# Conditioned transformer block: recurrent and attention mixing, then product-key routed experts

A Trainium2 kernel in Tile, and a series of changes to it. Each change is traced through the code, then its result is given.

The kernel projects a normalised, modulated input through streamed weights. Each streamed float32 weight and each activation it meets is split into a high and a low float32r part, and `mm3` adds three products into one PSUM bank. A Python-side `Clock` interleaves a filler generator (the projections) with spawned generators such as `rwkv`, `route` and `gates`, and so fixes the order in which instructions are traced. Pools with a few slots per tag hold the tiles; a slot is handed on when the last reader of its tile is done. After mixing, `route` picks 16 key pairs per head and token, `gates` turns them into a gate table in `g_d`, and experts are combined densely for 320 tokens and by gathered rows for the rest.

## The inputs

The reference program's inputs, by name, type and shape:

~~~text
x: float32 [1, 512, 2048]
c: float32 [1, 2048]
w_ada: float32 [1, 2048, 12288]
b_ada: float32 [1, 12288]
norm_mix_w: float32 [1, 2048]
w_in: float32 [1, 2048, 7624]
fox_q_norm_w: float32 [1, 128]
fox_k_norm_w: float32 [1, 128]
fox_f_bias: float32 [1, 8]
rwkv_mu: float32 [1, 3520]
rwkv_w0: float32 [1, 1024]
rwkv_w_up: float32 [1, 96, 1024]
rwkv_a0: float32 [1, 1024]
rwkv_a_up: float32 [1, 96, 1024]
rwkv_g_up: float32 [1, 256, 1024]
rwkv_k_k: float32 [1, 1024]
rwkv_k_a: float32 [1, 1024]
rwkv_r_k: float32 [1, 16, 64]
rwkv_ln_w: float32 [1, 1024]
rwkv_ln_b: float32 [1, 1024]
w_out: float32 [1, 2048, 2048]
norm_ffn_w: float32 [1, 2048]
peer_w_query: float32 [1, 2048, 2048]
peer_sub_keys: float32 [1, 8, 2, 128, 128]
peer_u: float32 [1, 16384, 2048]
peer_v: float32 [1, 16384, 2048]
~~~

## The kernel

This version passes the check below. Parts that the changes do not touch are left out, as marked.

~~~python
from contextlib import ExitStack
import concourse.bass as bass
import concourse.tile as tile
from concourse import mybir
from concourse.masks import make_identity
from concourse._compat import with_exitstack
F32 = mybir.dt.float32
F32R = mybir.dt.float32r
U32 = mybir.dt.uint32
I32 = mybir.dt.int32
AF = mybir.ActivationFunctionType
ALU = mybir.AluOpType
AX = mybir.AxisListType
PSUM = bass.MemoryType.PSUM
DRAM = bass.MemoryType.DRAM
P = 128
T = 512
D = 2048
NK = D // P
NFB = 8
CH = 32
NT = T // P
PRE = 3
SOLVE = 15.6
NW = 23
EXP_M05 = 0.6065306597126334
@with_exitstack
def block_kernel(ctx: ExitStack, tc: tile.TileContext, I: dict, O: dict, dbg=None):
    nc = tc.nc
    dbg = dbg or {}
    V, S, G, PE = nc.vector, nc.scalar, nc.gpsimd, nc.tensor
    const = ctx.enter_context(tc.tile_pool(name="const", bufs=1))
    dram = ctx.enter_context(tc.tile_pool(name="dram", bufs=1, space=DRAM))
    ident = const.tile([P, P], F32, name="ident")
    make_identity(nc, ident)
    ones = const.tile([P, P], F32, name="ones")
    G.memset(ones, 1.0)
    cvals = const.tile([P, 4], F32, name="cvals")
# ... lines 39 to 43 left out
    mhalf = const.tile([P, NT], F32, name="mhalf")
    G.memset(mhalf, -0.5)
    mod = const.tile([P, 6, NK], F32, name="mod")
    nw = const.tile([P, 2, NK], F32, name="nw")
    nc.sync.dma_start(nw, I["nw"])
    c16 = const.tile([P, NK], F32, name="c16")
    nc.sync.dma_start(c16, I["c16"])
    ba = const.tile([P, 96], F32, name="ba")
    nc.sync.dma_start(ba, I["bada"])
    mus = const.tile([P, 28], F32, name="mus")
    nc.sync.dma_start(mus, I["mu"])
    rwp = const.tile([P, 8, 8], F32, name="rwp")
    nc.sync.dma_start(rwp, I["rwp"])
    foxp = const.tile([P, 4], F32, name="foxp")
    nc.sync.dma_start(foxp, I["foxp"])
    ymix_d = dram.tile([NK, P, T], F32, name="ymix_d")
    x1_d = dram.tile([NK, P, T], F32, name="x1_d")
    bigp = ExitStack()
    p_h = bigp.enter_context(tc.tile_pool(name="p_h", bufs=1))
    hh = p_h.tile([P, NK, T], F32R, name="hh")
    hl = p_h.tile([P, NK, T], F32R, name="hl")
    p_w = bigp.enter_context(tc.tile_pool(name="p_w", bufs=1))
    adp = ExitStack()
    p_ad = adp.enter_context(tc.tile_pool(name="p_ad", bufs=1, side="right"))
    ps_pj = bigp.enter_context(tc.tile_pool(name="ps_pj", bufs=2, space=PSUM, reuse_waits="tile"))
    ps = bigp.enter_context(tc.tile_pool(name="psx", bufs=4, space=PSUM, reuse_waits="tile"))
    psc = bigp.enter_context(tc.tile_pool(name="psc", bufs=1, space=PSUM, reuse_waits="tile"))
    def bank(name):
        return ps.tile([P, T], F32, tag="g", name=name)
    def pbank(tag, name):
        return psc.tile([P, T], F32, tag=tag, name=name)
    def pjbank(name):
        return ps_pj.tile([P, T], F32, tag="pj", name=name)
    HK = NK // 2
    more = []
    def load_w(src, tag):
        strm.n_raw += 1
        pool, t_, b_ = (more[0], "raw+", 2) if more and strm.n_raw % 5 < 2 else (p_w, "raw", 3)
        raw = pool.tile([P, HK, P], F32, tag=t_, name=tag + "raw", bufs=b_)
        nc.sync.dma_start(raw, src)
        return raw, tag
    def split_raw(raw, tag):
        wh = p_w.tile([P, HK, P], F32R, tag="wh", name=tag + "h", bufs=3)
        wl = p_w.tile([P, HK, P], F32R, tag="wl", name=tag + "l", bufs=3)
        S.copy(wh, raw)
        V.tensor_tensor(wl, raw, wh.bitcast(F32), op=ALU.subtract)
        return wh, wl
    def mm3(ps, ah, al, bh, bl, first, last):
        PE.matmul(ps, ah, bh, start=first, stop=False)
        PE.matmul(ps, ah, bl, start=False, stop=False)
        PE.matmul(ps, al, bh, start=False, stop=last)
    class Stream:
        SPLIT = 3
        def __init__(self, units):
            self.units, self.raw, self.split, self.at, self.part = units, [], [], 0, []
            self.n_raw, self.load, self.bufs = 0, 5, 3
        def ahead(self, load=None):
            n = len(self.units)
            while len(self.raw) < min(self.at + (load or self.load), n):
                if len(self.raw) >= len(self.split) + self.bufs:
                    self.split.append(split_raw(*self.raw[len(self.split)]))
                self.raw.append(load_w(*self.units[len(self.raw)]))
            while len(self.split) < min(self.at + self.SPLIT, len(self.raw)):
                self.split.append(split_raw(*self.raw[len(self.split)]))
        def next(self):
            self.ahead()
            w, self.split[self.at] = self.split[self.at], None
            self.at += 1
            return w
        def half(self, ps, a, n=T):
            wh, wl = self.next()
            for k in range(HK):
                kk = a * HK + k
                mm3(ps[:, :n], wh[:, k, :], wl[:, k, :], hh[:, kk, :n], hl[:, kk, :n], kk == 0, kk == NK - 1)
                yield 0.65 * n / T, 0.0
        def project(self, tag, n=T):
            x = pjbank(tag + "ps")
            for a in range(2):
                yield from self.half(x, a, n)
            return x
        def outer(self, out, ks, need=None):
            for k in ks:
                while need is not None and k not in need:
                    yield 0.3, 0.0
                for x in out:
                    if not self.part:
                        wh, wl = self.next()
                        self.part = [(wh[:, i, :], wl[:, i, :]) for i in range(HK)]
                    mm3(x, *self.part.pop(0), hh[:, k, :], hl[:, k, :], k == 0, k == NK - 1)
                    yield 0.65, 0.0
    def halves(src, tag):
        return [(src[:, a * HK:(a + 1) * HK, :], f"{tag}_{a}") for a in range(2)]
    def drain(gen):
        while True:
            try:
                next(gen)
            except StopIteration as e:
                return e.value
    class Clock:
        def __init__(self):
            self.now, self.gens, self.n, self.v = 0.0, [], 0, 0.0
        def dve(self, cost):
            self.v = max(self.v, self.now) + cost
            return self.v - self.now
        def spawn(self, gen, prio=0, delay=0.0):
            self.gens.append([self.now + delay, prio, self.n, gen])
            self.n += 1
        def run(self, filler):
            live = True
            while live or self.gens:
                due = [g for g in self.gens if g[0] <= self.now]
                if due:
                    g = min(due, key=lambda g: g[1:3])
                    r = next(g[3], None)
                    if r is None:
                        self.gens.remove(g)
                    else:
                        self.now += r[0]
                        g[0] = self.now + r[1]
                elif live:
                    r = next(filler, None)
                    if r is None:
                        live = False
                    else:
                        self.now += r[0]
                else:
                    self.now = min(g[0] for g in self.gens)
    def table_set(name):
        return tc.issue_after(tc.keep_in_program_order(S.preload_act_table_set(name)).ins)
    def split_h(k, h):
        S.copy(hh[:, k, :], h)
        V.tensor_tensor(hl[:, k, :], h, hh[:, k, :].bitcast(F32), op=ALU.subtract)
    class Norm:
        def __init__(self, pool, tag):
            self.pool, self.tag, self.ps = pool, tag, bank(tag + "ss")
        def add(self, sq, first, last):
            for t in range(NT):
                PE.matmul(self.ps[:, t:t + 1], sq[:, t * P:(t + 1) * P], ones[:, 0:1], start=(first and t == 0),
                          stop=(last and t == NT - 1))
        def rstd(self):
            rc = self.pool.tile([P, 2, NT], F32, name=self.tag + "rc")
            V.tensor_scalar(rc[:, 0, :], self.ps[:, :NT], 1.0 / D, 1e-6, op0=ALU.mult, op1=ALU.add)
            G.tensor_tensor(rc[:, 1, :], rc[:, 0, :], mhalf, op=ALU.pow)
            yield
            dg = self.pool.tile([P, NT, P], F32, name=self.tag + "dg")
            for t in range(NT):
                V.tensor_scalar(dg[:, t, :], ident, rc[:, 1, t:t + 1], None, op0=ALU.mult)
            rs = bank(self.tag + "rs")
            PE.matmul(rs, ones, dg.rearrange("p t f -> p (t f)"), start=True, stop=True)
            return rs
    rq = [("R", i, j) for i in range(1, 8) for j in range(3)]
    fq = [("F", h, i) for h in range(8) for i in range(4)]
    NE = P
    ND = 320
    HB = T - P - ND
    TG = 32
    NTG = ND // TG
    GG = 4
    GB = 8
    NG = NE // GB
    NB = 11
    wix = {"R": lambda a, b: 4 + 3 * a + b, "F": lambda a, b: 28 + 4 * a + b}
    units = [(I["win0"][i], f"win0_{i}") for i in range(14)]
    later = []
    for w, ng in (("wout", 4), ("wq", 4)):
        later += [(I[w + "0"][i], f"{w}0_{i}") for i in range(2 * ng)]
        later += [u for n in range(ng, NK) for u in halves(I[w][n], f"{w}{n}")]
    plan = []
    for e in range(NB):
        later += halves(I["uT"][e], f"u{e}")
    for g in range(NG + 1):
        for b in range(GB):
            if g < NG:
                if g * GB + b >= NB:
                    later += halves(I["uT"][g * GB + b], f"u{g * GB + b}")
                plan.append(("s", g * GB + b))
            if g:
                for d in (2 * b, 2 * b + 1):
# ... lines 222 to 225 left out
    with ExitStack() as x0:
        x0.enter_context(tc.manual_schedule(engines={mybir.EngineType.DVE, mybir.EngineType.PE}))
        p0 = x0.enter_context(tc.tile_pool(name="ph0", bufs=1, reuse_waits="tile"))
        KD, WB = 14, 11
        sg = p0.tile([P, NK], F32, name="sg")
# ... lines 231 to 233 left out
        xt = p0.tile([P, NK, T], F32, name="xt")
        def ada_load(jj):
            w = []
            for a in (7, 0, 1, 2, 3, 4, 5, 6):
                w.append(p0.tile([P, 2, T], F32, tag="wada", name=f"wada{jj}{a}", bufs=WB))
                nc.sync.dma_start(w[-1], I["wada"][jj, :, a * 2:(a + 1) * 2, :])
            return w[1:] + w[:1]
        def ada_part(jj, w, acc):
            for k in range(KD, NK):
# ... lines 243 to 245 left out
                else:
                    pr = p0.tile([P, T], F32, tag="prd", name=f"prd{jj}{k}", bufs=2)
# ... lines 248 to 259 left out
        def ada_sum(jj, acc):
            for m in (1, 0):
                for a in range(2):
                    n = m * 16 + 2 * jj + a
                    cs = slice((2 * m + a) * P, (2 * m + a + 1) * P)
                    PE.matmul(psm[:, n:n + 1], acc[:, cs], ones[:, 0:1], start=True, stop=True)
        def ada_mod(jj):
            for m in (1, 0):
                n = m * 16 + 2 * jj
                V.tensor_tensor(mod.rearrange("p m k -> p (m k)")[:, n:n + 2], psm[:, n:n + 2], ba[:, n:n + 2],
                                op=ALU.add)
        def first_h(k):
            wm = p0.tile([P, 1], F32, tag="wm", name=f"wm{k}", bufs=2)
            V.scalar_tensor_tensor(wm, mod[:, 1, k:k + 1], 1.0, nw[:, 0, k:k + 1], op0=ALU.add, op1=ALU.mult)
            xn = xt[:, k, :]
            V.tensor_mul(xn, xn, rs)
            S.activation(xn, xn, AF.Identity, bias=mod[:, 0, k:k + 1], scale=wm)
            S.copy(hh[:, k, :], xn)
            G.tensor_tensor(hl[:, k, :], xn, hh[:, k, :].bitcast(F32), op=ALU.subtract)
            if "h" in dbg:
                nc.sync.dma_start(dbg["h"][k], xn)
# ... lines 281 to 285 left out
        accs = lambda jj: [p0.tile([P, T], F32, tag=f"acc{i}", name=f"acc{jj}{i}", bufs=2) for i in range(3)]
        norm = Norm(p0, "n1")
        xs = [p0.tile([P, T], F32, tag=f"acc{i}", name=f"n1x{i}", bufs=2) for i in range(2)]
        for k in range(NK):
            x = xs[k] if k < 2 else p0.tile([P, T], F32, tag=("prd", "acc2")[k % 2], name=f"n1sq{k}", bufs=2)
# ... lines 291 to 303 left out
        rs = p0.tile([P, T], F32, name="rs")
# ... lines 305 to 322 left out
    def ada_late(pool, pace):
        steps = [(n, a) for n in range(32, 96, 2) for a in range(0, NK, 2)]
        def load(n, a):
            w = pool.tile([P, 2, 2 * P], F32, tag="ada", name=f"wadl{n}_{a}", bufs=2)
            nc.sync.dma_start(w, I["wada2"][n // 2 - 16, :, a:a + 2, :])
            return w
        w, prev = load(*steps[0]), None
        for i, (n, a) in enumerate(steps):
            nxt = load(*steps[i + 1]) if i + 1 < len(steps) else None
            if a == 0:
                acc = pool.tile([P, 2 * P], F32, tag="adacc", name=f"accl{n}", bufs=2)
# ... lines 334 to 348 left out
    def ada_sum(n, acc):
        psa = (bank(f"psa{n}") if done["h"] else pbank("pu", f"psa{n}"))[:, 0:2]
        for j in range(2):
            PE.matmul(psa[:, j:j + 1], acc[:, j * P:(j + 1) * P], ones[:, 0:1], start=True, stop=True)
        V.tensor_tensor(mod[:, n // NK, n % NK:n % NK + 2], psa, ba[:, n:n + 2], op=ALU.add)
        done["ada"] = n + 2
    with ExitStack() as mx:
        pc = mx.enter_context(tc.tile_pool(name="pc", bufs=1))
        p1 = mx.enter_context(tc.tile_pool(name="p1", bufs=1, reuse_waits="tile"))
        bones = pc.tile([P, P], F32R, name="bones")
        cen = pc.tile([P, P], F32R, name="cen")
        mask = pc.tile([P, 2, P], F32, name="mask")
# ... lines 361 to 366 left out
        rmask = pc.tile([P, T], F32, name="rmask")
        V.memset(rmask, 1.0)
        V.memset(rmask.rearrange("p (c s) -> p c s", s=CH)[:, :, 0:1], 0.0)
        zid = pc.tile([P, CH, 8], F32, name="zid")
# ... lines 371 to 376 left out
        st = [pc.tile([P, P], F32, name=f"st{i}") for i in range(2)]
        for x in st:
            G.memset(x, 0.0)
        zb = pc.tile([P, 2, NT, P], F32, name="zb")
        G.memset(zb, 0.0)
        omu = pc.tile([P, 28], F32, name="omu")
        V.tensor_scalar(omu, mus, -1.0, 1.0, op0=ALU.mult, op1=ALU.add)
        rwc = pc.tile([P, NFB], F32, name="rwc")
        V.tensor_scalar(rwc, rwp[:, :, 3], -1.0, 1.0, op0=ALU.mult, op1=ALU.add)
        V.tensor_mul(foxp[:, 3:4], foxp[:, 0:1], foxp[:, 1:2])
        md = dram.tile([2, 32, CH, CH], F32, name="md")
        zd = dram.tile([2, 32, CH, CH], F32, name="zd")
        ncum_d = dram.tile([8, T], F32, name="ncum_d")
        def shift(psrc, dst, bi, np_=P):
            tmp = p1.tile([P, T], F32, tag="w", name=f"sh{bi}", bufs=NW)
            V.memset(tmp[:, 0:1], 0.0)
            S.activation(tmp[:np_, 1:T], psrc[:np_, 0:T - 1], AF.Copy, scale=mus[:np_, bi:bi + 1])
            V.scalar_tensor_tensor(dst[:np_], psrc[:np_], omu[:np_, bi:bi + 1], tmp[:np_], op0=ALU.mult, op1=ALU.add)
        tw = pc.tile([P, T], F32, name="tw")
        adz = pc.tile([P, T], F32, name="adz")
        sgd = pc.tile([P, 2, T], F32, name="sgd")
        def t2(name):
            return p1.tile([P, T], F32, tag="w", name=name, bufs=NW)
# ... lines 400 to 406 left out
        def parts(x, name, hi=None, lo=None):
            hi, lo = hi or t2(name + "h"), lo or t2(name + "l")
            S.copy(hi.bitcast(F32R), x)
            G.tensor_tensor(lo.bitcast(F32R), x, hi, op=ALU.subtract)
            return hi.bitcast(F32R), lo.bitcast(F32R)
        def by_exact(out, w, ab):
            for i, x in enumerate(ab):
                PE.matmul(out, w, x, start=(i == 0), stop=(i == 1))
# ... lines 415 to 441 left out
        def emit(k, y):
            if "ymix" in dbg:
                nc.sync.dma_start(dbg["ymix"][k], y)
            if done["h"]:
                split_h(k, y)
                placed.add(k)
            else:
                nc.sync.dma_start(ymix_d[k], y)
                ready.add(k)
        def place(k):
            while k not in ready:
                if k in placed:
                    return
                yield 0.0, 1.0
            y = t2(f"ym{k}")
            nc.sync.dma_start(y, ymix_d[k])
            split_h(k, y)
            placed.add(k)
            yield 0.0, 0.0
        def rwkv(fb, r, k, v):
            n = str(fb)
            par = lambda i: rwp[:, fb, i:i + 1]
            up = p1.tile([P, 4, P], F32, tag="up", name="up" + n, bufs=2)
# ... lines 465 to 496 left out
            ar = p1.tile([P, 2, T], F32, tag="ar", name="ar" + n, bufs=2)
# ... lines 498 to 500 left out
            pend = p1.tile([P, T // CH, 1], F32, tag="pend", name="pend" + n, bufs=2)
# ... lines 502 to 517 left out
            qk = p1.tile([P, NT, 2, P], F32, tag="qk", name="qk" + n)
            qb = p1.tile([P, NT, 2, P], F32, tag="qb", name="qb" + n)
# ... lines 520 to 522 left out
            def transposed(i, src):
                tok[i] = t2(f"tok{i}" + n).rearrange("p (t f) -> p t f", f=P)
                b0 = bank(f"tr{i}" + n)
                for t in range(NT):
                    PE.transpose(b0[:, t * P:(t + 1) * P], src[:, t * P:(t + 1) * P], ident)
                S.copy(tok[i], b0.rearrange("p (t f) -> p t f", f=P))
            def gram(i, u, dst):
# ... lines 530 to 537 left out
                for h in range(2):
                    bv = bs[h].rearrange("p (u w t) -> p u w t", u=2, w=2)
                    mn = p1.tile([P, 2, P], F32, tag="mn", name=f"mn{i}{u}{h}s" + n, bufs=3)
# ... lines 541 to 553 left out
            mnc = p1.tile([P, 2, NT, CH], F32, tag="mnc", name="mnc" + n)
# ... lines 555 to 560 left out
            msys = p1.tile([P, CH, CH], F32, tag="msys", name="msys" + n)
# ... lines 562 to 568 left out
            zz = p1.tile([P, CH, 8], F32, tag="zz", name="zz" + n)
# ... lines 570 to 588 left out
            for s_ in range(CH - 2, -1, -1):
                m = CH - s_
                pr = p1.tile([P, 8, CH], F32, tag="pr", name=f"pr{s_}" + n)
                V.tensor_tensor(pr[:, :, :m], zz[:, s_:, :].rearrange("p t j -> p j t"),
                                msys[:, s_:s_ + 1, s_:].to_broadcast([P, 8, m]), op=ALU.mult)
                V.tensor_reduce(zz[:, s_, :], pr[:, :, :m], axis=AX.X, op=ALU.add)
                if s_ % 4 == 3:
                    yield 0.0, 2.11
# ... lines 597 to 605 left out
            transposed(2, bkb[1])
            yield 0.25, SOLVE
            done["z"] = fb
            b0 = bank("uh" + n)
            b1 = bank("ah" + n)
            for t in range(NT):
                for h in range(2):
                    cs = slice((2 * t + h) * 64, (2 * t + h + 1) * 64)
                    PE.matmul(b0[:, cs], z[:, h, t, :], xx[:, cs], start=True, stop=True)
            for t in range(NT):
                for h in range(2):
                    PE.matmul(b1[h * 64:(h + 1) * 64, t * P:(t + 1) * P], tok[0][:, t, h * 64:(h + 1) * 64],
                              z[:, h, t, :], start=True, stop=True)
            uh = t2("uh" + n)
            S.copy(uh, b0)
            aht = t2("aht" + n)
            V.tensor_copy(aht, b1)
            yield 2.6, 0.78
            by = bank("y" + n)
            for c_ in range(T // CH):
                t, q = divmod(c_, 4)
                qs = slice(q * 32, (q + 1) * 32)
                us = slice(t * P, (t + 1) * P)
                cs = slice(c_ * CH, (c_ + 1) * CH)
                so, sn = st[c_ % 2], st[(c_ + 1) % 2]
                last = c_ + 1 == T // CH
                if c_:
                    pw = pbank("pw", f"pw{c_}" + n)[:, :P]
                    PE.matmul(pw, aht[:, us], so, start=True, stop=True)
                    V.tensor_tensor(uh[qs, us], uh[qs, us], pw[qs], op=ALU.add)
                else:
                    for h in range(2):
                        G.memset(so[h * 64:h * 64 + 64, h * 64:h * 64 + 64], 0.0)
                yield 0.21, 0.55
                if not last:
                    pu = pbank("pu", f"pu{c_}" + n)[:, :64]
                    for h in range(2):
                        hs = slice(h * 64, h * 64 + 64)
                        PE.matmul(pu[hs], tok[2][qs, t, hs], tok[3][qs, t, hs], start=True, stop=False)
                    for h in range(2):
                        hs = slice(h * 64, h * 64 + 64)
                        PE.matmul(pu[hs], tok[1][qs, t, hs], uh[qs, t * P + h * 64:t * P + h * 64 + 64],
                                  start=False, stop=True)
                    for h in range(2):
                        hs = slice(h * 64, h * 64 + 64)
                        V.scalar_tensor_tensor(sn[hs, hs], so[hs, hs], pend[hs, c_, :], pu[hs],
                                               op0=ALU.mult, op1=ALU.add)
                if q == 3:
                    PE.matmul(by[:, cs], so, ar[:, 1, cs], start=False, stop=False)
                    for h in range(2):
                        hs = slice(h * 64, h * 64 + 64)
                        PE.matmul(by[hs, us], tok[3][:, t, hs], qk[:, t, h, :], start=False, stop=False)
                    for h in range(2):
                        hs = slice(h * 64, h * 64 + 64)
                        PE.matmul(by[hs, us], uh[:, t * P + h * 64:t * P + h * 64 + 64], qb[:, t, h, :],
                                  start=False, stop=True)
                else:
                    PE.matmul(by[:, cs], so, ar[:, 1, cs], start=(q == 0), stop=False)
                yield (1.2 if q == 3 else 0.5), 0.25
            done["chain"] = fb
            y, yh = t2("y" + n), t2("yh" + n)
            S.copy(yh.bitcast(F32R), by)
            V.tensor_tensor(y.bitcast(F32R), by, yh, op=ALU.subtract)
            yield 0.0, 1.0
            b0 = bank("yc" + n)
            by_exact(b0, cen, (yh.bitcast(F32R), y.bitcast(F32R)))
            yc = t2("ycs" + n)
            S.copy(yc, b0)
            y2 = t2("y2" + n)
            S.activation(y2, b0, AF.Square)
# ... lines 676 to 693 left out
        def rstd(ss, n, scale):
            m = p1.tile([P, 2, NT], F32, tag="rq", name="rq" + n, bufs=2)
            x, y = (m[:, i, :] for i in range(2))
            V.tensor_scalar(x, ss, scale, 1e-6, op0=ALU.mult, op1=ALU.add)
            G.tensor_tensor(y, x, mhalf, op=ALU.pow)
            return y
# ... lines 700 to 712 left out
        def fox_k(hd, pj):
# ... lines 714 to 720 left out
            ss = p1.tile([P, NT], F32, tag="kss", name="kss" + n, bufs=1)
# ... lines 722 to 748 left out
        def fox_g(hd, pj):
# ... lines 750 to 757 left out
            pt = p1.tile([P, 10, P], F32, tag="pt", name="pt" + n)
            off = [0, 4, 7, 9]
            def attend(i):
                L = (i + 1) * P
# ... lines 762 to 767 left out
                m = p1.tile([P, 4], F32, tag="m", name=f"m{i}" + n, bufs=2)
# ... lines 769 to 799 left out
        def fill():
            ck.spawn(ada_late(p_ad, 3.6), 2)
            rkv = [t2(x + "0") for x in "rkv"]
            for b in range(3):
                shift(first[b], rkv[b], 4 + 8 * b)
            for i in range(4):
                lora_post(i, first[3 + i])
            ck.spawn(rwkv(0, *rkv), 0)
            plan = []
            def decide():
                if not rq and not fq:
                    return
                r = rq and (rq[0][2] or done["z"] >= rq[0][1] - 2 or not fq)
                plan.append((rq if r else fq).pop(0))
                o, a, b = plan[-1]
                strm.units += halves(I["win"][wix[o](a, b)], f"w{o}{a}{b}")
                if not rq and not fq:
                    strm.units += later
            for _ in range(2):
                decide()
            while plan:
                o, a, b = plan.pop(0)
                decide()
                ps_ = yield from strm.project(f"w{o}{a}{b}")
                if o == "R":
                    if b == 0:
                        rkv = []
                    z_ = t2(f"{'rkv'[b]}{a}")
                    shift(ps_, z_, 4 + 8 * b + a)
                    rkv.append(z_)
                    if b == 2:
                        ck.spawn(rwkv(a, *rkv), 0)
                else:
                    ck.spawn((fox_q, fox_k, fox_v, fox_g)[b](a, ps_), 1)
            done["h"] = True
            while done["ada"] < 48:
                yield 0.3, 0.0
            for k in range(NK):
                ck.spawn(place(k), 3)
            wo.extend([pjbank("wo0ps"), pjbank("wo1ps"), pbank("pw", "wo2ps"), pbank("pu", "wo3ps")])
            yield from strm.outer(wo, range(NK), placed)
        ck.run(fill())
    g_d = dram.tile([NTG, P, NE, TG], F32, name="g_d")
    def blocks(out, tag):
        yield from out
        for n in range(len(out), NK):
            r = yield from strm.project(f"{tag}{n}")
            yield r
    p_t = bigp.enter_context(tc.tile_pool(name="p_t", bufs=1, reuse_waits="tile"))
    SL = (P, HB)
    h2t = [p_t.tile([P, D], F32, name=f"h2t{i}") for i in range(2)]
    idx = [p_t.tile([P, SL[i]], I32, name=f"idx{i}") for i in range(2)]
    gat = [p_t.tile([P, SL[i]], F32, name=f"gat{i}") for i in range(2)]
    with ExitStack() as ox:
        po = ox.enter_context(tc.tile_pool(name="po", bufs=1, reuse_waits="tile"))
        x1 = po.tile([P, NK, T], F32, name="x1")
        norm = Norm(po, "n2")
        sq = {}
        def evac():
            n = 0
            for pj in blocks(wo, "wo"):
# ... lines 861 to 863 left out
                xr = po.tile([P, T], F32, tag="xr", name=f"xr{n}", bufs=2)
                nc.sync.dma_start(xr, I["xT"][:, n, :])
                V.scalar_tensor_tensor(x1[:, n, :], pj, mod[:, 2, n:n + 1], xr, op0=ALU.mult, op1=ALU.add)
                sq[n] = po.tile([P, T], F32, tag="sq", name=f"n2sq{n}", bufs=3)
# ... lines 868 to 878 left out
        wm2 = po.tile([P, NK], F32, name="wm2")
        V.scalar_tensor_tensor(wm2, mod[:, 4, :], 1.0, nw[:, 1, :], op0=ALU.add, op1=ALU.mult)
        for k in range(NK):
# ... lines 882 to 887 left out
            if "h2" in dbg:
                nc.sync.dma_start(dbg["h2"][k], xn)
        wq = [pjbank("wq0ps"), pjbank("wq1ps"), pbank("pw", "wq2ps"), pbank("pu", "wq3ps")]
        drain(strm.outer(wq, range(NK)))
        xd = po.tile([P, NK, 2, HB], F32, name="xd")
        V.tensor_copy(xd, x1[:, :, None, ND:ND + HB].to_broadcast([P, NK, 2, HB]))
        for i in range(2):
            for k in range(0, NK, 4):
                bt = bank(f"h2t{i}{k}")
                for m in range(4):
                    src = xd[:, k + m].rearrange("p a t -> p (a t)") if i else x1[:, k + m, T - P:]
                    PE.transpose(bt[:, m * P:(m + 1) * P], src, ident)
                S.copy(h2t[i][:, k * P:(k + 4) * P], bt)
        if "x1" in dbg:
            nc.sync.dma_start(dbg["x1"], x1_d)
    p_a = bigp.enter_context(tc.tile_pool(name="p_a", bufs=1, reuse_waits="tile"))
    act = {}
    def scores(e):
        ps = yield from strm.project(f"u{e}", ND)
        act[e] = p_a.tile([P, ND], F32, tag="at", name=f"at{e}", bufs=NB)
        S.activation(act[e], ps[:, :ND], AF.Gelu)
    with ExitStack() as rx:
        pr = rx.enter_context(tc.tile_pool(name="pr", bufs=1, reuse_waits="tile"))
        iota = pr.tile([P, P], F32, name="iota")
        G.iota(iota, pattern=[[1, P]], base=0, channel_multiplier=0, allow_small_or_imprecise_dtypes=True)
        sel = pr.tile([P, 3, NT, P], F32, name="sel")
        NEG = -3e38
        rr = ExitStack()
        px = rr.enter_context(tc.tile_pool(name="px", bufs=1, side="right", reuse_waits="tile"))
        done["route"] = done["sc"] = 0
        def route(n, pj, tops):
            h, p_ = divmod(n, 2)
            tv, ti = tops
            while done["sc"] < n - 1:
                yield 0.0, 0.5
            sk = px.tile([P, P], F32, tag="sk", name=f"sk{n}", bufs=2)
            nc.sync.dma_start(sk, I["sk"][n])
            qs = px.tile([P, T], F32, tag="qs", name=f"qs{n}", bufs=3)
            S.copy(qs, pj)
            yield 0.0, 1.0
            b0 = bank(f"sc{n}")
            for t in range(NT):
                PE.matmul(b0[:, t * P:(t + 1) * P], qs[:, t * P:(t + 1) * P], sk, start=True, stop=True)
            sc = px.tile([P, NT, P], F32, tag="sc", name=f"scs{n}", bufs=3)
            S.copy(sc.rearrange("p t k -> p (t k)"), b0)
            yield 0.85, 1.0
            for t in range(NT):
                V.max(tv[:, p_, t, 0:8], sc[:, t, :])
                V.max_index(ti[:, p_, t, 0:8], tv[:, p_, t, 0:8], sc[:, t, :])
                s2 = px.tile([P, 256], F32, tag="s2", name=f"s2{n}{t}", bufs=2)
                V.match_replace(s2[:, :P], tv[:, p_, t, 0:8], sc[:, t, :], NEG)
                V.max(tv[:, p_, t, 8:16], s2[:, :P])
                V.max_index(ti[:, p_, t, 8:16], tv[:, p_, t, 8:16], s2[:, :P])
                yield 0.0, ck.dve(1.05)
            done["sc"] += 1
            if not p_:
                done["route"] += 1
                return
            bv = px.tile([P, NT, 16], F32, tag="bv", name=f"bv{h}", bufs=2)
            bi = px.tile([P, 3, NT, 16], U32, tag="bi", name=f"bi{h}", bufs=2)
            for t in range(NT):
                cd = px.tile([P, 16, 16], F32, tag="cd", name=f"cd{h}{t}", bufs=2)
                V.tensor_tensor(cd, tv[:, 0, t, :, None].to_broadcast([P, 16, 16]),
                                tv[:, 1, t, None, :].to_broadcast([P, 16, 16]), op=ALU.add)
                cf = cd.rearrange("p a b -> p (a b)")
                V.max(bv[:, t, 0:8], cf)
                V.max_index(bi[:, 0, t, 0:8], bv[:, t, 0:8], cf)
                s2 = px.tile([P, 256], F32, tag="s2", name=f"c2{h}{t}", bufs=2)
                V.match_replace(s2, bv[:, t, 0:8], cf, NEG)
                V.max(bv[:, t, 8:16], s2)
                V.max_index(bi[:, 0, t, 8:16], bv[:, t, 8:16], s2)
                yield 0.0, ck.dve(2.05)
            V.tensor_scalar(bi[:, 1], bi[:, 0], 4, None, op0=ALU.logical_shift_right)
            V.tensor_scalar(bi[:, 2], bi[:, 0], 15, None, op0=ALU.bitwise_and)
            bf = px.tile([P, 2, NT * 16], F32, tag="bf", name=f"bf{h}", bufs=2)
            V.tensor_copy(bf, bi[:, 1:3].rearrange("p a t s -> p a (t s)"))
            tf = px.tile([P, 2, NT, 16], F32, tag="tf", name=f"tf{h}", bufs=2)
            V.tensor_copy(tf, ti)
            gx = sel[:, 2, :, h * 16:(h + 1) * 16]
            V.tensor_tensor(gx, bv, bv[:, :, 0:1].to_broadcast([P, NT, 16]), op=ALU.subtract)
            eqs = []
            for q_ in range(2):
                eq = px.tile([P, NT, 16, 16], F32, tag="eq", name=f"eq{h}{q_}", bufs=2)
                V.tensor_tensor(eq.rearrange("p t s a -> p (t s) a"),
                                bf[:, q_, :, None].to_broadcast([P, NT * 16, 16]),
                                iota[:, None, :16].to_broadcast([P, NT * 16, 16]), op=ALU.is_equal)
                eqs.append(eq)
            yield 0.0, ck.dve(3.0) + 0.5
            S.activation(gx, gx, AF.Exp)
            for q_ in range(2):
                V.tensor_tensor(eqs[q_], eqs[q_], tf[:, q_, :, None, :].to_broadcast([P, NT, 16, 16]), op=ALU.mult)
            yield 0.0, ck.dve(2.4)
            gs = px.tile([P, NT, 1], F32, tag="gs", name=f"gs{h}", bufs=2)
            V.tensor_reduce(gs[:, :, 0], gx, axis=AX.X, op=ALU.add)
            V.reciprocal(gs, gs)
            V.tensor_tensor(gx, gx, gs.to_broadcast([P, NT, 16]), op=ALU.mult)
            for q_ in range(2):
                V.tensor_reduce(sel[:, q_, :, h * 16:(h + 1) * 16], eqs[q_], axis=AX.X, op=ALU.add)
            ck.dve(2.6)
            done["route"] += 1
        NTD = (ND + P - 1) // P
        selT = pr.tile([P, 3, NTD * P], F32, name="selT")
        def gates():
            while done["route"] < NK:
                yield 0.0, 1.0
            rr.close()
            pg = rx.enter_context(tc.tile_pool(name="pg", bufs=1, side="right", reuse_waits="tile"))
            fi = pr.tile([P, 2, P], F32, name="fi")
            fb = pr.tile([P, 2, HB], F32, name="fb")
            V.scalar_tensor_tensor(fi, sel[:, 0, NT - 2:, :], float(P), sel[:, 1, NT - 2:, :],
                                   op0=ALU.mult, op1=ALU.add)
            nc.sync.dma_start(fb[:HB, 0, :], fi[HB:, 0, :HB])
            nc.sync.dma_start(fb[:HB, 1, :], sel[HB:, 2, NT - 2, :HB])
            V.tensor_copy(fb[HB:, 0, :], fi[HB:, 0, HB:])
            V.tensor_copy(fb[HB:, 1, :], sel[HB:, 2, NT - 2, HB:])
            V.tensor_copy(idx[0], fi[:, 1, :])
            V.tensor_copy(gat[0], sel[:, 2, NT - 1, :])
            for i in range(3):
                b0 = bank(f"st{i}")
                for t in range(NTD):
                    PE.transpose(b0[:, t * P:(t + 1) * P], sel[:, i, t, :], ident)
                S.copy(selT[:, i, :], b0[:, :NTD * P])
            V.tensor_copy(idx[1], fb[:, 0, :])
            V.tensor_copy(gat[1], fb[:, 1, :])
            yield 0.6, 1.0
            def quad(i, t0):
                return selT[:, i, t0:t0 + 4, None].to_broadcast([P, 4, P])
            io4 = iota[:, None, :].to_broadcast([P, 4, P])
            def onehots(x):
                q, t0 = x % (TG // 4), x * 4
                oa = pg.tile([P, 4, P], F32, tag="oa", name=f"oa{t0}", bufs=3)
                ob = pg.tile([P, 4, P], F32, tag="ob", name=f"ob{t0}", bufs=3)
                if q % 4 == 3:
                    for u in range(4):
                        S.activation(oa[:, u, :], iota, AF.Abs, bias=selT[:, 0, t0 + u:t0 + u + 1], scale=-1.0)
                    S.activation(oa, oa, AF.Relu, bias=cvals[:, 2:3], scale=-1.0)
                else:
                    V.tensor_tensor(oa, io4, quad(0, t0), op=ALU.is_equal)
                for u in range(4):
                    V.tensor_scalar(ob[:, u, :], iota, selT[:, 1, t0 + u:t0 + u + 1],
                                    selT[:, 2, t0 + u:t0 + u + 1], op0=ALU.is_equal, op1=ALU.mult)
                return oa, ob
            nq = TG // 4
            ahead = [onehots(0), onehots(1)]
            yield 0.0, 2.5
            for x in range(NTG * nq):
                tg, q = divmod(x, nq)
                if q == 0:
                    gst = pg.tile([P, NE, TG], F32, tag="gst", name=f"gst{tg}", bufs=2)
                oa, ob = ahead.pop(0)
                b0 = bank(f"gp{tg}_{q}")
                for u in range(4):
                    PE.matmul(b0[:, u * P:(u + 1) * P], oa[:, u, :], ob[:, u, :], start=True, stop=True)
                S.copy(gst[:, :, q * 4:(q + 1) * 4].rearrange("p j t -> p t j"),
                       b0.rearrange("p (t j) -> p t j", j=P))
                if q == nq - 1:
                    nc.sync.dma_start(g_d[tg], gst)
                if x + 2 < NTG * nq:
                    ahead.append(onehots(x + 2))
                yield 0.85, 0.3
        ck = Clock()
        def fill2():
            n = 0
            for ps_ in blocks(wq, "wq"):
                if isinstance(ps_, tuple):
                    yield ps_
                    continue
                while done["route"] < n - 3:
                    yield 0.3, 0.0
                if n % 2 == 0:
                    tops = (px.tile([P, 2, NT, 16], F32, tag="tv", name=f"tv{n}", bufs=2),
                            px.tile([P, 2, NT, 16], U32, tag="ti", name=f"ti{n}", bufs=2))
                ck.spawn(route(n, ps_, tops))
                n += 1
            for _ in range(4):
                yield 1.0, 0.0
            ck.spawn(gates(), delay=12.0)
            for e in range(NB):
                yield from scores(e)
        ck.run(fill2())
        if "sel" in dbg:
            nc.sync.dma_start(dbg["sel"], sel)
    with ExitStack() as ex:
        ex.enter_context(tc.manual_schedule(engines={mybir.EngineType.Pool, mybir.EngineType.DVE}))
        pe = ex.enter_context(tc.tile_pool(name="pe", bufs=1, reuse_waits="tile"))
        acc = pe.tile([P, NK, ND], F32, name="acc")
        dot = [pe.tile([P, SL[i]], F32, name=f"dot{i}") for i in range(2)]
        fold = pe.tile([P, HB], F32, name="fold")
        WC = ND // 2
        wx = [pe.tile([P, 2, WC], F32R, name=f"wx{i}") for i in range(2)]
        more.append(pe)
        strm.load, strm.bufs = 8, 5
        W = {}
# ... lines 1081 to 1083 left out
        NS = len(gathers)
        def gather(s_):
            if s_ >= NS:
                return
            side, i, c_ = gathers[s_]
            b_ = pe.tile([P, D], F32, tag="rows", name=f"rows{s_}", bufs=4)
            G.indirect_dma_start(out=b_, out_offset=None, in_=I["vn" if side else "un"],
                                 in_offset=bass.IndirectOffsetOnAxis(ap=idx[i][:, c_:c_ + 1], axis=0))
            rows[s_] = b_
# ... lines 1093 to 1107 left out
        def weigh(e):
            g, b = divmod(e, GG)
            if b == 0:
                gts[g] = pe.tile([P, NTG, GG, TG], F32, tag="gt", name=f"gt{g}", bufs=2)
                nc.sync.dma_start(gts[g], g_d[:, :, g * GG:(g + 1) * GG, :].rearrange("n i j t -> i n j t"))
            av = act[e].rearrange("p (n t) -> p n t", t=TG)
            V.tensor_tensor(av, av, gts[g][:, :, b, :], op=ALU.mult)
        def split_w(e):
            s_ = e % (GB + 1)
            wh, wl = wx if s_ == GB else (x[:, 2 * s_:2 * s_ + 2, ND:ND + WC] for x in (hh, hl))
            at = act.pop(e).rearrange("p (k t) -> p k t", t=WC)
            S.copy(wh, at)
            V.tensor_tensor(wl, at, wh.bitcast(F32), op=ALU.subtract)
            W[e] = (wh, wl)
        def combine(g, d):
            vh, vl = strm.next()
            po_ = bank(f"po{g}_{d}")[:, :ND]
            for b in range(GB):
                mm3(po_, vh[:, b, :], vl[:, b, :], *W[g * GB + b], b == 0, b == GB - 1)
            if g == 0:
                V.tensor_copy(acc[:, d, :], po_)
            else:
                V.tensor_tensor(acc[:, d, :], acc[:, d, :], po_, op=ALU.add)
# ... lines 1131 to 1134 left out
        def fetch(n):
            xf[n] = pe.tile([P, 4, T], F32, tag="rows", name=f"xf{n}", bufs=4)
            for m in range(4):
                nc.sync.dma_start(xf[n][:, m, :], x1_d[n + m])
        def tail(n):
            bt = bank(f"bt{n}")
            for m in range(2):
                ds = slice((n + m) * P, (n + m + 1) * P)
                o = m * 256
                PE.matmul(bt[:, o:o + HB], h2t[1][:, ds], fold, start=True, stop=True)
                PE.matmul(bt[:, o + HB:o + HB + P], h2t[0][:, ds], ident, start=True, stop=True)
                tails[n + m] = bt[:, o:o + HB + P]
        def store(n):
            xr = xf[n // 4 * 4][:, n % 4, :]
            V.scalar_tensor_tensor(xr[:, ND:], tails.pop(n), mod[:, 5, n:n + 1], xr[:, ND:], op0=ALU.mult, op1=ALU.add)
            V.scalar_tensor_tensor(xr[:, :ND], acc[:, n, :], mod[:, 5, n:n + 1], xr[:, :ND], op0=ALU.mult, op1=ALU.add)
            nc.sync.dma_start(O["out"][n], xr)
# ... lines 1152 to 1185 left out
def host_inputs(inputs):
    import numpy as np
    g = {k: np.asarray(v) for k, v in inputs.items()}
    A = np.ascontiguousarray
# ... lines 1190 to 1209 left out
    def outer(b):
        s = b.transpose(2, 0, 1, 3).reshape(-1, 8, P, P)
        return A(s.transpose(0, 2, 1, 3))
# ... lines 1213 to 1242 left out
def kernel(**inputs):
# ... lines 1244 to 1248 left out
    ins = {n: nc.dram_tensor(n, a.shape, mybir.dt.from_np(a.dtype), kind="ExternalInput").ap()
           for n, a in arrays.items()}
    out = nc.dram_tensor("out", (NK, P, T), F32, kind="ExternalOutput").ap()
# ... lines 1252 to 1257 left out
~~~

## The check

Each version is built for the chip and then run in the instruction-level simulator with its race detector on. The run must end, and the outputs must be finite and agree with the reference within bounds. A version can fail by a data race (a PSUM bank conflict among them), a semaphore race, a deadlock, NaN or inf, wrong values, a read of memory that it has not written, or a refusal by the build. The simulator fills memory that was never written with NaN and refuses most reads of bytes that still belong to an earlier tile. Tile gives a tile its slot at its first write; tiles of one tag take their slots in the order in which the code first writes them, while other ready work may be reordered; a deadlock over slots is found when the kernel is built.

## Change 1, to the kernel above

~~~diff
--- before.py
+++ after.py
@@ -86,7 +86,8 @@
         wh = p_w.tile([P, HK, P], F32R, tag="wh", name=tag + "h", bufs=3)
         wl = p_w.tile([P, HK, P], F32R, tag="wl", name=tag + "l", bufs=3)
         S.copy(wh, raw)
-        V.tensor_tensor(wl, raw, wh.bitcast(F32), op=ALU.subtract)
+        eng = G if tag[:4] == "win0" or tag[:2] == "wq" else V
+        eng.tensor_tensor(wl, raw, wh.bitcast(F32), op=ALU.subtract)
         return wh, wl
     def mm3(ps, ah, al, bh, bl, first, last):
         PE.matmul(ps, ah, bh, start=first, stop=False)
@@ -202,6 +203,7 @@
     GB = 8
     NG = NE // GB
     NB = 11
+    LAST = 3
     wix = {"R": lambda a, b: 4 + 3 * a + b, "F": lambda a, b: 28 + 4 * a + b}
     units = [(I["win0"][i], f"win0_{i}") for i in range(14)]
     later = []
@@ -836,6 +838,8 @@
                 yield 0.3, 0.0
             for k in range(NK):
                 ck.spawn(place(k), 3)
+            while done["chain"] < NFB - 1:
+                yield 0.3, 0.0
             wo.extend([pjbank("wo0ps"), pjbank("wo1ps"), pbank("pw", "wo2ps"), pbank("pu", "wo3ps")])
             yield from strm.outer(wo, range(NK), placed)
         ck.run(fill())
@@ -910,6 +914,8 @@
         pr = rx.enter_context(tc.tile_pool(name="pr", bufs=1, reuse_waits="tile"))
         iota = pr.tile([P, P], F32, name="iota")
         G.iota(iota, pattern=[[1, P]], base=0, channel_multiplier=0, allow_small_or_imprecise_dtypes=True)
+        i256 = pr.tile([P, 16], F32, name="i256")
+        V.tensor_scalar(i256, iota[:, :16], 256.0, None, op0=ALU.mult)
         sel = pr.tile([P, 3, NT, P], F32, name="sel")
         NEG = -3e38
         rr = ExitStack()
@@ -957,12 +963,14 @@
                 V.max(bv[:, t, 8:16], s2)
                 V.max_index(bi[:, 0, t, 8:16], bv[:, t, 8:16], s2)
                 yield 0.0, ck.dve(2.05)
-            V.tensor_scalar(bi[:, 1], bi[:, 0], 4, None, op0=ALU.logical_shift_right)
-            V.tensor_scalar(bi[:, 2], bi[:, 0], 15, None, op0=ALU.bitwise_and)
+            V.tensor_scalar(bi[:, 1], bi[:, 0], 240, 4, op0=ALU.bitwise_and, op1=ALU.logical_shift_left)
+            V.tensor_scalar(bi[:, 2], bi[:, 0], 15, 8, op0=ALU.bitwise_and, op1=ALU.logical_shift_left)
             bf = px.tile([P, 2, NT * 16], F32, tag="bf", name=f"bf{h}", bufs=2)
             V.tensor_copy(bf, bi[:, 1:3].rearrange("p a t s -> p a (t s)"))
             tf = px.tile([P, 2, NT, 16], F32, tag="tf", name=f"tf{h}", bufs=2)
             V.tensor_copy(tf, ti)
+            V.tensor_tensor(tf.rearrange("p a t s -> p (a t) s"), tf.rearrange("p a t s -> p (a t) s"),
+                            i256[:, None, :].to_broadcast([P, 2 * NT, 16]), op=ALU.add)
             gx = sel[:, 2, :, h * 16:(h + 1) * 16]
             V.tensor_tensor(gx, bv, bv[:, :, 0:1].to_broadcast([P, NT, 16]), op=ALU.subtract)
             eqs = []
@@ -1017,7 +1025,7 @@
                 q, t0 = x % (TG // 4), x * 4
                 oa = pg.tile([P, 4, P], F32, tag="oa", name=f"oa{t0}", bufs=3)
                 ob = pg.tile([P, 4, P], F32, tag="ob", name=f"ob{t0}", bufs=3)
-                if q % 4 == 3:
+                if q % 2:
                     for u in range(4):
                         S.activation(oa[:, u, :], iota, AF.Abs, bias=selT[:, 0, t0 + u:t0 + u + 1], scale=-1.0)
                     S.activation(oa, oa, AF.Relu, bias=cvals[:, 2:3], scale=-1.0)
@@ -1037,14 +1045,16 @@
                 oa, ob = ahead.pop(0)
                 b0 = bank(f"gp{tg}_{q}")
                 for u in range(4):
-                    PE.matmul(b0[:, u * P:(u + 1) * P], oa[:, u, :], ob[:, u, :], start=True, stop=True)
-                S.copy(gst[:, :, q * 4:(q + 1) * 4].rearrange("p j t -> p t j"),
-                       b0.rearrange("p (t j) -> p t j", j=P))
+                    PE.matmul(b0.rearrange("p (j t) -> p t j", t=4)[:, u, :], oa[:, u, :], ob[:, u, :],
+                              start=True, stop=True)
+                S.copy(gst[:, :, q * 4:(q + 1) * 4], b0.rearrange("p (j t) -> p j t", t=4))
                 if q == nq - 1:
-                    nc.sync.dma_start(g_d[tg], gst)
+                    nc.sync.dma_start(g_d[tg, :, :GB], gst[:, :GB])
+                    nc.sync.dma_start(g_d[tg, :, GB:], gst[:, GB:])
                 if x + 2 < NTG * nq:
                     ahead.append(onehots(x + 2))
                 yield 0.85, 0.3
+            done["gates"] = True
         ck = Clock()
         def fill2():
             n = 0
@@ -1062,7 +1072,12 @@
             for _ in range(4):
                 yield 1.0, 0.0
             ck.spawn(gates(), delay=12.0)
-            for e in range(NB):
+            done["gates"] = False
+            for e in range(NB - LAST):
+                yield from scores(e)
+            while not done["gates"]:
+                yield 0.3, 0.0
+            for e in range(NB - LAST, NB):
                 yield from scores(e)
         ck.run(fill2())
         if "sel" in dbg:
~~~

The change moves some weight-split subtractions to GpSimd, makes `fill` wait on `done["chain"]`, rescales the routing indices by 256, re-lays the gate tiles and holds back the last `scores`. Two things are to be checked: whether the wait lets the last `rwkv` finish with `pw` and `pu` before `wo` takes them, and whether `eq`, built from `bf` and `iota`, selects the index `sel` needs from `tf`.

`done["chain"]` receives `fb` after the 16 passes of the chunk loop, and `NFB - 1` is 7, so `fill` keeps yielding until that loop of `rwkv(7)` has been traced in full. Its writes and reads of `pw` and `pu` then stand before the first write of the `wo` tiles. `done["h"]` is already true, so `ada_sum` asks for `bank`. The two banks pass on cleanly.

`bi[:, 0]` holds a position 16a + b in a 16 by 16 table. `bi[:, 1]` becomes its bits 240 shifted left by 4, which is 256a; `bi[:, 2]` becomes 256b; and entry k of `tf` gains 256k. `eq` still compares `bf` by `ALU.is_equal` with `iota[:, None, :16]`, whose values are 0 to 15.

For a = 2 it seeks 512 among them and finds nothing, so the row of `eq` is zero, and the product with `tf` and the `ALU.add` reduction put 0 in `sel`. Only a = 0 or b = 0 matches. Every pair but (0, 0) loses at least one index, and its gate goes to a wrong expert unless what it lost was 0.

Verdict: it gives wrong values.

Result: the version gave wrong values.

~~~text
output 0 (1, 512, 2048): relative error 1.705e-01 (under 2e-2 is asked for); farthest at (0, 275, 1869): 37.03693389892578 for -28.83157730102539
~~~

## Change 2, to the kernel above

~~~diff
--- before.py
+++ after.py
@@ -612,8 +612,6 @@
                 for h in range(2):
                     cs = slice((2 * t + h) * 64, (2 * t + h + 1) * 64)
                     PE.matmul(b0[:, cs], z[:, h, t, :], xx[:, cs], start=True, stop=True)
-            for t in range(NT):
-                for h in range(2):
                     PE.matmul(b1[h * 64:(h + 1) * 64, t * P:(t + 1) * P], tok[0][:, t, h * 64:(h + 1) * 64],
                               z[:, h, t, :], start=True, stop=True)
             uh = t2("uh" + n)
@@ -631,17 +629,20 @@
                 last = c_ + 1 == T // CH
                 if c_:
                     pw = pbank("pw", f"pw{c_}" + n)[:, :P]
-                    PE.matmul(pw, aht[:, us], so, start=True, stop=True)
+                    PE.matmul(pw[qs], aht[:, cs], so, start=True, stop=True)
                     V.tensor_tensor(uh[qs, us], uh[qs, us], pw[qs], op=ALU.add)
                 else:
                     for h in range(2):
                         G.memset(so[h * 64:h * 64 + 64, h * 64:h * 64 + 64], 0.0)
-                yield 0.21, 0.55
+                pu = None
                 if not last:
                     pu = pbank("pu", f"pu{c_}" + n)[:, :64]
                     for h in range(2):
                         hs = slice(h * 64, h * 64 + 64)
                         PE.matmul(pu[hs], tok[2][qs, t, hs], tok[3][qs, t, hs], start=True, stop=False)
+                PE.matmul(by[:, cs], so, ar[:, 1, cs], start=(q == 0), stop=False)
+                yield 0.55, 0.19
+                if not last:
                     for h in range(2):
                         hs = slice(h * 64, h * 64 + 64)
                         PE.matmul(pu[hs], tok[1][qs, t, hs], uh[qs, t * P + h * 64:t * P + h * 64 + 64],
@@ -651,17 +652,12 @@
                         V.scalar_tensor_tensor(sn[hs, hs], so[hs, hs], pend[hs, c_, :], pu[hs],
                                                op0=ALU.mult, op1=ALU.add)
                 if q == 3:
-                    PE.matmul(by[:, cs], so, ar[:, 1, cs], start=False, stop=False)
                     for h in range(2):
                         hs = slice(h * 64, h * 64 + 64)
                         PE.matmul(by[hs, us], tok[3][:, t, hs], qk[:, t, h, :], start=False, stop=False)
-                    for h in range(2):
-                        hs = slice(h * 64, h * 64 + 64)
                         PE.matmul(by[hs, us], uh[:, t * P + h * 64:t * P + h * 64 + 64], qb[:, t, h, :],
                                   start=False, stop=True)
-                else:
-                    PE.matmul(by[:, cs], so, ar[:, 1, cs], start=(q == 0), stop=False)
-                yield (1.2 if q == 3 else 0.5), 0.25
+                yield (1.0 if q == 3 else 0.2), 0.45
             done["chain"] = fb
             y, yh = t2("y" + n), t2("yh" + n)
             S.copy(yh.bitcast(F32R), by)
@@ -914,12 +910,10 @@
         NEG = -3e38
         rr = ExitStack()
         px = rr.enter_context(tc.tile_pool(name="px", bufs=1, side="right", reuse_waits="tile"))
-        done["route"] = done["sc"] = 0
+        done["route"] = 0
         def route(n, pj, tops):
             h, p_ = divmod(n, 2)
             tv, ti = tops
-            while done["sc"] < n - 1:
-                yield 0.0, 0.5
             sk = px.tile([P, P], F32, tag="sk", name=f"sk{n}", bufs=2)
             nc.sync.dma_start(sk, I["sk"][n])
             qs = px.tile([P, T], F32, tag="qs", name=f"qs{n}", bufs=3)
@@ -939,7 +933,6 @@
                 V.max(tv[:, p_, t, 8:16], s2[:, :P])
                 V.max_index(ti[:, p_, t, 8:16], tv[:, p_, t, 8:16], s2[:, :P])
                 yield 0.0, ck.dve(1.05)
-            done["sc"] += 1
             if not p_:
                 done["route"] += 1
                 return
@@ -1052,8 +1045,6 @@
                 if isinstance(ps_, tuple):
                     yield ps_
                     continue
-                while done["route"] < n - 3:
-                    yield 0.3, 0.0
                 if n % 2 == 0:
                     tops = (px.tile([P, 2, NT, 16], F32, tag="tv", name=f"tv{n}", bufs=2),
                             px.tile([P, 2, NT, 16], U32, tag="ti", name=f"ti{n}", bufs=2))
~~~

The change reorders the matmuls of the `rwkv` chain, narrows the `pw` product to one chunk, and removes the waits on `done["sc"]` and `done["route"]` that paced `route`. Two things are to be checked: whether `pw[qs]` from `aht[:, cs]` holds every value that `uh[qs, us]` adds, and whether interleaved `route` generators claim `tv`, `ti` and `s2` in an order that lets every slot be released.

`cs` starts at `c_ * CH`, which is `t * P + q * 32`, so `aht[:, cs]` is the 32 columns of `aht[:, us]` at `qs`. Their product fills partitions `qs` of `pw` over all 128 columns, and the add into `uh[qs, us]` reads only `pw[qs]`. That sum is complete.

`blocks` first yields the four finished `wq` tiles, so `fill2` spawns `route(0)` to `route(3)` before its own first yield, and no `while` holds any of them back. On the `Clock` each spends 0.85 on score matmuls and returns 1.0 later, while each `t` step books 1.05 through `ck.dve`. The `s2` tiles are therefore first written in the order s200, s210, s201, s220, s211, s230, and only then s202.

Tag `sc` has three slots, held by scs0, scs1 and scs2 until their `t` = 3 reads. Those routes still need s202, s212 and s221, which stand behind s230 in tag `s2`. s230 reads scs3, whose `S.copy` needs an `sc` slot. None is ever released, and the build ends in a deadlock.

Verdict: it deadlocks.

Result: the version deadlocked.

~~~text
DeadlockException: Deadlock detected!
Tile scs3_12510 (needed by I-12511, InstTensorCopy from kernel.py::926) is waiting for a slot of tag 'sc' of pool 'px' (bufs=3); all of that tag's slots are held by scs0_12483, scs1_12490, scs2_12497.
Tile sk9_13259 (needed by I-13260, InstDMACopy from kernel.py::918) is waiting for a slot of tag 'sk' of pool 'px' (bufs=2); all of that tag's slots are held by sk7_13019, sk8_13135.
Tile sc7_13040 (needed by I-13041, InstMatmult from kernel.py::924) is waiting for a slot of tag 'g' of pool 'psx' (bufs=4); all of that tag's slots are held by sc3_12505, sc4_12657, sc5_12787, sc6_12911.
Tile qs10_13388 (needed by I-13389, InstTensorCopy from kernel.py::920) is waiting for a slot of tag 'qs' of pool 'px' (bufs=3); all of that tag's slots are held by qs7_13021, qs8_13137, qs9_13261.
[cut]
~~~

## Change 3, to the kernel above

~~~diff
--- before.py
+++ after.py
@@ -612,8 +612,6 @@
                 for h in range(2):
                     cs = slice((2 * t + h) * 64, (2 * t + h + 1) * 64)
                     PE.matmul(b0[:, cs], z[:, h, t, :], xx[:, cs], start=True, stop=True)
-            for t in range(NT):
-                for h in range(2):
                     PE.matmul(b1[h * 64:(h + 1) * 64, t * P:(t + 1) * P], tok[0][:, t, h * 64:(h + 1) * 64],
                               z[:, h, t, :], start=True, stop=True)
             uh = t2("uh" + n)
@@ -636,12 +634,15 @@
                 else:
                     for h in range(2):
                         G.memset(so[h * 64:h * 64 + 64, h * 64:h * 64 + 64], 0.0)
-                yield 0.21, 0.55
+                pu = None
                 if not last:
                     pu = pbank("pu", f"pu{c_}" + n)[:, :64]
                     for h in range(2):
                         hs = slice(h * 64, h * 64 + 64)
                         PE.matmul(pu[hs], tok[2][qs, t, hs], tok[3][qs, t, hs], start=True, stop=False)
+                PE.matmul(by[:, cs], so, ar[:, 1, cs], start=(q == 0), stop=False)
+                yield 0.55, 0.19
+                if not last:
                     for h in range(2):
                         hs = slice(h * 64, h * 64 + 64)
                         PE.matmul(pu[hs], tok[1][qs, t, hs], uh[qs, t * P + h * 64:t * P + h * 64 + 64],
@@ -651,17 +652,12 @@
                         V.scalar_tensor_tensor(sn[hs, hs], so[hs, hs], pend[hs, c_, :], pu[hs],
                                                op0=ALU.mult, op1=ALU.add)
                 if q == 3:
-                    PE.matmul(by[:, cs], so, ar[:, 1, cs], start=False, stop=False)
                     for h in range(2):
                         hs = slice(h * 64, h * 64 + 64)
                         PE.matmul(by[hs, us], tok[3][:, t, hs], qk[:, t, h, :], start=False, stop=False)
-                    for h in range(2):
-                        hs = slice(h * 64, h * 64 + 64)
                         PE.matmul(by[hs, us], uh[:, t * P + h * 64:t * P + h * 64 + 64], qb[:, t, h, :],
                                   start=False, stop=True)
-                else:
-                    PE.matmul(by[:, cs], so, ar[:, 1, cs], start=(q == 0), stop=False)
-                yield (1.2 if q == 3 else 0.5), 0.25
+                yield (1.0 if q == 3 else 0.2), 0.45
             done["chain"] = fb
             y, yh = t2("y" + n), t2("yh" + n)
             S.copy(yh.bitcast(F32R), by)
~~~

The change interleaves the `uh` and `ah` matmuls and, in the chunk loop of `rwkv`, issues the first `pu` matmuls and the state product into `by` before the yield. Two things are to be checked: whether `pu`, open across that yield, can always be finished and released when `ada_sum` also asks for it, and whether `by` keeps each partial sum under the new order of `start` flags.

Tag `pu` has one slot. The `start=True` matmuls come before `yield 0.55, 0.19`; the `uh` matmuls and `V.scalar_tensor_tensor` that release it come after. While `done["h"]` is false, `ada_sum` can be traced in that gap and ask for the tag. Its tile then waits for the release, which needs `tok[1]`, `uh`, `so` and `pend`, none of them made from the columns of `mod` that it writes, so this ready work may go ahead of it. Apart from that slot `ada_sum` takes only `acc`, `ones` and `ba`, and its add frees the slot. No circle closes. The 16 chunks' yields sum to 25.44 where they summed to 26.96, and the delays among them, in which `fill` can move on, to 10.24 where they summed to 12.8, so `fill` gains no time on the chain before it gives `pw` and `pu` to `wo`.

`by` is one bank. Per `t` the only `start=True` is at `q == 0`, traced after the previous group's last matmul; the Trainium skill's PSUM page says it clears written bits, not data. The states of `q` 1 to 3 meet clear bits and overwrite their own 32 columns. The matmuls into `by[hs, us]` follow all four and add, and the two `hs` halves share no quadrant. Every partial sum is kept.

Verdict: it passes the check.

Result: the version passed the check.

## Change 4, on top of change 3

~~~diff
--- before.py
+++ after.py
@@ -629,7 +629,7 @@
                 last = c_ + 1 == T // CH
                 if c_:
                     pw = pbank("pw", f"pw{c_}" + n)[:, :P]
-                    PE.matmul(pw, aht[:, us], so, start=True, stop=True)
+                    PE.matmul(pw[qs], aht[:, cs], so, start=True, stop=True)
                     V.tensor_tensor(uh[qs, us], uh[qs, us], pw[qs], op=ALU.add)
                 else:
                     for h in range(2):
@@ -1013,7 +1013,7 @@
                 q, t0 = x % (TG // 4), x * 4
                 oa = pg.tile([P, 4, P], F32, tag="oa", name=f"oa{t0}", bufs=3)
                 ob = pg.tile([P, 4, P], F32, tag="ob", name=f"ob{t0}", bufs=3)
-                if q % 4 == 3:
+                if q % 2:
                     for u in range(4):
                         S.activation(oa[:, u, :], iota, AF.Abs, bias=selT[:, 0, t0 + u:t0 + u + 1], scale=-1.0)
                     S.activation(oa, oa, AF.Relu, bias=cvals[:, 2:3], scale=-1.0)
@@ -1033,11 +1033,12 @@
                 oa, ob = ahead.pop(0)
                 b0 = bank(f"gp{tg}_{q}")
                 for u in range(4):
-                    PE.matmul(b0[:, u * P:(u + 1) * P], oa[:, u, :], ob[:, u, :], start=True, stop=True)
-                S.copy(gst[:, :, q * 4:(q + 1) * 4].rearrange("p j t -> p t j"),
-                       b0.rearrange("p (t j) -> p t j", j=P))
+                    PE.matmul(b0.rearrange("p (j t) -> p t j", t=4)[:, u, :], oa[:, u, :], ob[:, u, :],
+                              start=True, stop=True)
+                S.copy(gst[:, :, q * 4:(q + 1) * 4], b0.rearrange("p (j t) -> p j t", t=4))
                 if q == nq - 1:
-                    nc.sync.dma_start(g_d[tg], gst)
+                    nc.sync.dma_start(g_d[tg, :, :GB], gst[:, :GB])
+                    nc.sync.dma_start(g_d[tg, :, GB:], gst[:, GB:])
                 if x + 2 < NTG * nq:
                     ahead.append(onehots(x + 2))
                 yield 0.85, 0.3
~~~

The change computes only the current chunk's rows of `pw`, builds every second `oa` on ScalarE, and has the gate matmuls write `b0` with stride four, storing `gst` in two DMAs. Two things are to be checked: whether `pw[qs]` from `aht[:, cs]` gives the rows that `uh[qs, us]` adds, and whether four strided `start=True` matmuls leave all of `b0` intact in the order `gst` expects.

`cs` begins at `t * P + q * 32`, so `aht[:, cs]` is columns `qs` of `aht[:, us]`. A matmul's output row comes from one stationary column, so row r of `pw[qs]` is row q * 32 + r of the full product, contracted over the same 128 partitions of `so`. The other 96 partitions of `pw` stay unwritten, and the only reader, the add into `uh[qs, us]`, takes `pw[qs]`. Nothing unwritten is read.

In `gates`, matmul `u` writes columns 4j + u of `b0` for j from 0 to 127, so the four cover all 512 columns once. Each has `start=True`, which by the PSUM page of the Trainium skill clears the bank's written bits and leaves its data; as no column is accumulated, nothing is lost. `S.copy` reads `b0` as (j, t) with `t=4`, so `gst[:, j, q * 4 + u]` gets column j of product `u`, the place that `gst` expects. The two DMAs cover j below `GB` and from `GB` on, so all 128 rows reach `g_d`. The ScalarE form of `oa` already served `q` 3 and 7 and now also serves 1 and 5.

Verdict: it passes the check.

Result: the version passed the check.
